# A change to a kernel

A Trainium2 kernel in raw Bass. Each change is traced through the code before it is run; then its result is given, and at the end why.

## The inputs

From the reference program:

~~~python
D_MODEL = 1024
BATCH = 1
SEQ = 256
DEPTH = 1
N_META = 16
RET_HEADS = 8
RET_QK_DIM = 128
RET_V_DIM = 128
RET_CHUNK = 128
ROPE_BASE = 10000.0
LRU_WIDTH = D_MODEL
LRU_BLOCKS = 4
LRU_BLOCK = LRU_WIDTH // LRU_BLOCKS
CONV_WIDTH = 4
LRU_C = 8.0
FFN_HIDDEN = ((8 * D_MODEL // 3 + 255) // 256) * 256
RET_QK = RET_HEADS * RET_QK_DIM
RET_V = RET_HEADS * RET_V_DIM
IN_COLS = 2 * RET_QK + 2 * RET_V + 2 * LRU_WIDTH + 2 * D_MODEL
NORM_EPS = 1e-6
CHUNK = 64
D_MIX = D_MODEL
D_MLSTM = D_MIX // 2
N_MLSTM_HEADS = 4
DH_MLSTM = D_MLSTM // N_MLSTM_HEADS
CONV_W = 4
D_GMLP = D_MIX - D_MLSTM
N_GMLP_GROUPS = 8
DG_GMLP = D_GMLP // N_GMLP_GROUPS
GMLP_BLOCK = 128
D_IN = 4 * D_MLSTM + 2 * N_MLSTM_HEADS + 2 * D_GMLP
N_EXPERT_GROUPS = 4
EXPERTS_PER_GROUP = 8
N_EXPERTS = N_EXPERT_GROUPS * EXPERTS_PER_GROUP
TOP_K = 2
D_FF_EXPERT = 512
MOE_BLOCK = 128
EPS = 1e-6
_drawn_inputs = setup_inputs
def setup_inputs(seed=0):
    out = dict(first_inputs(seed))
    for name, value in second_inputs(seed + 1).items():
        if name != "x":
            out[name + "_2"] = value
    return out
def setup_inputs(seed=0):
    import zlib
    import numpy as np
    out = dict(_drawn_inputs(seed))
    spreads = {}
    factors = {'lru_ba': 64.0,
     'lru_bx': 44.841,
     'b_igate_2': 64.0,
     'g_mlstm_out_2': 12.014,
     'g_gmlp_v_2': 49.28,
     'b_spatial_2': 64.0,
     'g_gmlp_out_2': 11.611,
     'b_router_group_2': 48.812,
     'b_router_expert_2': 24.703,
     'final_g_2': 8.382,
     'ffn_norm_w': 2.741,
     'norm2_g_2': 7.123}
    for name, (base, spread) in spreads.items():
        noise = np.random.default_rng([zlib.crc32(name.encode()), seed]).standard_normal(out[name].shape)
        drawn = base * np.exp(spread * noise) if base else spread * noise
        out[name] = __import__('jax').numpy.asarray(drawn.astype(out[name].dtype))
    for name, factor in factors.items():
        out[name] = (out[name] * factor).astype(out[name].dtype)
    return out
~~~

## The kernel

This version passes the check below. Parts that the changes do not touch are left out, as marked.

~~~python
from contextlib import ExitStack
import numpy as np
import concourse.bass as bass
from concourse import mybir
F32 = mybir.dt.float32
F32R = mybir.dt.float32r
ALU = mybir.AluOpType
ACT = mybir.ActivationFunctionType
AX = mybir.AxisListType
P = 128
D = 1024
KT = D // P
# ... lines 13 to 80 left out
        self.sem, self.n = sem, 0
# ... lines 82 to 109 left out
PROJ += [("vg", (1, 2), (0, 1), "AA"), ("qk0", (0, 1, 2, 3), (3, 3, 4, 4), ".D.D"),
         ("qk1", (0, 1, 2, 3), (0, 0, 1, 1), ".D.D"), ("ug", (1, 2), (3, 4), "AA"),
         ("vm", (1, 2), (0, 1), "AA"), ("so", (1, 2), (3, 4), "AA"),
         ("o20", (1, 2), (0, 1), "DD"), ("o21", (1, 2), (3, 4), "DD")]
NAMES = [p[0] for p in PROJ]
def weight_chunks(io):
    w1, w2 = io["w_in"][0], io["w_in_2"][0]
    order = [8, 4, 9, 5, 0, 1, 2, 3, 6, 7, 14, 15, 10, 11]
    out = [(w1, 0, KT, 512 * c, 512) for c in order]
    out += [(w1, 0, KT, 512 * c, 512) for c in (12, 13)]
    out += [(io["w_branch_lru"][0], 0, KT, 512 * n, 512) for n in range(2)]
    out += [(io["w_branch_ret"][0], 0, KT, 512 * n, 512) for n in range(2)]
    out += [(io["w_out"][0], 0, KT, 512 * n, 512) for n in range(2)]
    for j in range(7):
        n = 512 if j < 5 else 256
        if j < 6:
            out.append((io["w_ffn_in"][0], 0, KT, 512 * j, n))
        if j == 5:
            out.append((io["w_ffn_in"][0], 0, KT, FH + 512 * j, n))
        if j:
            out.append((io["w_ffn_out"][0], 4 * (j - 1), 4 if j < 6 else 2, 0, 1024))
        if j < 5:
            out.append((io["w_ffn_in"][0], 0, KT, FH + 512 * j, n))
    out += [(w2, 0, KT, c, 512) for c in (2568, 0, 512, 2056, 1024, 1536)]
    out += [(io["w_out_2"][0], 0, KT, 512 * n, 512) for n in range(2)]
    return out
def build(nc, io, out):
    with ExitStack() as ctx:
        def sb(name, shape, dt=F32):
            return ctx.enter_context(nc.sbuf_tensor(name, shape, dt))
        def sem(name):
            return ctx.enter_context(nc.semaphore(name))
# ... lines 142 to 148 left out
        wif = R[:, 0, 2112:2176].rearrange("p (k n) -> p k n", k=KT)
# ... lines 150 to 153 left out
        sml = R[:, 5, 2048:2176]
        psum = [ctx.enter_context(nc.psum_tensor(f"pb{i}", [P, 512], F32)) for i in range(8)]
        sb("lead_in", [P, 8])
        with ExitStack() as cut:
# ... lines 158 to 160 left out
            wide_h, wide_l = sbr("ah", [P, KT, TT + NM]), sbr("al", [P, KT, TT + NM])
            ah, al = wide_h[:, :, NM:NM + TT], wide_l[:, :, NM:NM + TT]
            bh, bl = sbr("bh", [P, KT, T]), sbr("bl", [P, KT, T])
# ... lines 164 to 168 left out
        wh8, wl8 = sb("wh8", [P, 2, KT, 4], F32R), sb("wl8", [P, 2, KT, 4], F32R)
# ... lines 170 to 174 left out
        def reg(i, cols=None, n=None):
            v = R[:, i, :]
            return v[:, 0:cols].rearrange("p (a b) -> p a b", a=n) if n else v
        def flat(v):
            return v.rearrange("p a b -> p (a b)")
        X = reg(0, 2048, 2)
# ... lines 181 to 183 left out
        XS = reg(2, 2048, 2)
# ... lines 185 to 189 left out
        x32 = st[:, 2, 256:512].rearrange("p (k m) -> p k m", k=KT)
        cT, rT, iT = reg(3, 8 * TT, 8), reg(8, 8 * TT, 8), reg(9, 8 * TT, 8)
        aT, tT = reg(4, 8 * TT, 8), reg(2, 8 * TT, 8)
        dec = reg(7)[:, 0:H1 * TT].rearrange("p (a b) -> p a b", a=H1)
        kT, qT, V = reg(1, 8 * TT, 8), reg(6, 2048, 8), reg(5, 2048, 2)
        O, GR, GA, GB = reg(3, 2048, 2), reg(8, 2048, 2), reg(5, 2048, 2), reg(2, 2048, 2)
        LG = reg(4, 2048, 8)
        ssq = sml[:, 48:64].rearrange("p (t h) -> p t h", t=2)
        zf = iT[:, :, NM:TT]
        spl, nspl, tmp8, ttt = sml[:, 16:24], sml[:, 24:32], sml[:, 32:40], sml[:, 40:48]
        neg, tri = R[:, 8, 0:256], R[:, 8, 256:384]
        sel = R[0:4, 8, 384:896].rearrange("p (h m) -> p h m", h=4)
        gv, fnw = R[:, 8, 896:1408], R[:, 3, 0:1024]
        XO = reg(2, 2048, 2)
        wsp = R[:, 1, 1024:2048].rearrange("p (g s) -> p g s", g=8)
        sq = reg(7)[:, 1024:2048].rearrange("p (a b) -> p a b", a=2)
        qkT, cqT = R[:, 4, 0:8 * 259].rearrange("p (a b) -> p a b", a=8), reg(5, 2048, 8)
        VE = R[:, 6, 0:2 * 4 * 132].rearrange("p (t h d) -> p t h d", t=2, h=4)
        SO, UG = reg(7, 1024, 2), R[:, 7, 1024:2048].rearrange("p (a b) -> p a b", a=2)
        VG = reg(1, 1024, 2)
        acol = sml[:, 64:80].rearrange("p (t x h) -> p t x h", t=2, x=2)
        WS = R[:, 3, 0:1024].rearrange("p (g t) -> p g t", g=8)
        Y = reg(2, 2048, 2)
        yss, vss, gss = sml[:, 80:88], sml[:, 88:90], sml[:, 90:106]
        xss = sml[:, 90:92]
        tab, c40 = R[:, 6, 1024:2048], R[0:1, 6, 2048:2088]
        xT = R[:, 7, 0:2048].rearrange("p (k t) -> p k t", k=8)
# ... lines 217 to 223 stand in the diff
            (0, 128), (128, 256), (256, 288), (288, 320), (320, 352), (352, 384), (384, 896), (896, 1024)))
        def rows(j):
            v = R[0:4, 9, 1024:2048] if j < 4 else R[0:4, 6, 1056:2080]
            return v.rearrange("p (j t) -> p j t", j=4)[:, j % 4, :]
        def gates2(i):
            return tmpb[:, i - 1, :]
        def prods(i):
            return st[:, i - 1, :]
        col, cuts, PAGE = {}, [], []
        for page, names in enumerate((ROWS0, ROWS1, ROWS2)):
            PAGE.append(sum(n for _, _, _, n in cuts))
            at = 0
            for name, n in names:
                col[name] = PAGE[page] + at
                cuts.append((name, page, at, n))
                at += n
        assert PAGE == [0, 8, P]
        n_page2 = at
# ... lines 242 to 245 left out
        g2rows = par[:, P + n_page2 + KT:P + n_page2 + 2 * KT]
# ... lines 247 to 257 left out
        s_sq, s_nv, s_np, s_xs, s_nt, s_nh, s_nl = (sem(n) for n in (
            "squares", "mean", "rstd", "x_scaled", "x_turned", "x_hi", "x_lo"))
        s_hi, s_lo, s_mm = sem("w_hi"), sem("w_lo"), sem("w_products")
        s_ea, s_ev = sem("out_by_act"), sem("out_by_dve")
        s_conv, s_gm, s_gate = (sem(n) for n in ("conv", "gate_products", "gates"))
        s_rbc, s_rbt, s_rb = (sem(n) for n in ("scales_wide", "scales_turned", "scales_rows"))
        s_sa, s_sc, s_sqr = sem("scan_act"), sem("scan_dve"), sem("scan_sqrt")
        s_qk = sem("qkT")
        s_hs, s_hd, s_ho, s_hc = (sem(n) for n in ("head_scores", "head_decayed", "head_out", "head_copied"))
        s_zg, s_zm, s_zh, s_zl = (sem(n) for n in ("z_gelu", "z_product", "z_hi", "z_lo"))
        s_on, s_op, s_og = sem("o_mean"), sem("o_rstd"), sem("o_gated")
        s_gt, s_gh, s_gl = sem("go_turned"), sem("go_hi"), sem("go_lo")
        s_m, s_mt, s_mh, s_ml = sem("mixed"), sem("mixed_turned"), sem("mixed_hi"), sem("mixed_lo")
        s_ft, s_fh, s_fl, s_h2 = (sem(n) for n in ("hidden_turned", "hidden_hi", "hidden_lo", "residual"))
        s_f1, s_f1a, s_f1p = sem("final_dve"), sem("final_squares"), sem("final_rstd")
        s_dn, s_xh, s_xl = sem("down_half"), sem("x_normed_hi"), sem("x_normed_lo")
        s_w8h, s_w8l, s_gif = sem("if_hi"), sem("if_lo"), sem("if_products")
        s_cq, s_cs = sem("qk_conv"), sem("qk_silu")
        s_ra, s_rd, s_rc, s_rr = sem("rows_act"), sem("rows_dve"), sem("rows_turned"), sem("rows_columns")
        s_wt, s_ws = sem("ws_turned"), sem("ws_masked")
# ... lines 278 to 284 stand in the diff
        s_ch, s_sg, s_hp, s_htp, s_ht = (sem(n) for n in ("chunk_used", "silu", "hidden", "hid_turned", "hidT"))
        s_ypa, s_ypd, s_cb, s_sw, s_swp, s_swt = (sem(n) for n in (
            "down_act", "down_dve", "combined", "sel_weights", "sel_turned", "swT"))
        s_pg, s_rx, s_rw, s_cf = (sem(n) for n in ("weight_positions", "route_exp_in", "route_weights", "route_flag"))
        s_keep, s_lf, s_lo_a, s_lo_d = (sem(n) for n in ("tokens_kept", "last_by_g", "last_by_act", "last_by_dve"))
        s_pl, s_f0 = sem("slots_places"), sem("first_slots")
        s_eid, s_ln, s_lp, s_la = sem("block_experts"), sem("last_dve"), sem("last_rstd"), sem("last_squares")
        chunks = weight_chunks(io)
        N0 = len(chunks)
        assert N0 == len(PROJ)
        parts = []
        for i, (_, _, kn, _, n) in enumerate(chunks):
            if i and NAMES[i] in COLUMNS:
                parts.append([(i, b, KT, P) for b in range(4)])
                continue
            step = 1024 // n if n < 1024 else 1
            ks = list(range(0, kn, step))
            if i >= N0 - 2:
# ... lines 303 to 316 left out
        USED, ACC, OUT, PRIOR, user = [], {}, {}, {}, {}
        n_mm, n_out = 0, {"A": 0, "D": 0}
        for c, (p, *_) in enumerate(pieces):
            name, tiles, banks, by = PROJ[p]
            q = PIECES[p].index(c)
            if p and name in COLUMNS:
                n_mm += 1
                ACC[name, q] = n_mm
            elif c == PIECES[p][-1] and banks:
                for i in tiles:
                    n_mm += 1
                    ACC[name, i] = n_mm
# ... lines 329 to 331 left out
            if c == PIECES[p][-1]:
                ACC[name] = n_mm
# ... lines 334 to 405 left out
        def sync(e):
# ... lines 407 to 416 left out
            for i, (w, k0, kn, c0, n) in enumerate(chunks):
                if i == 0:
                    continue
                if i >= NS:
                    e.wait_ge(s_lo, PIECES[i - NS][-1] + 1)
                    if NAMES[i - NS] in ("v0", "v1"):
                        e.wait_ge(s_mm, ACC[NAMES[i - NS], 0])
# ... lines 424 to 431 left out
                w, p, per, k0, kn = chunk_source(m)
                for j in range(2):
                    v = w[2 * p + j].rearrange("(p k) n -> p k n", k=per)[:, k0:k0 + kn, :]
                    e.dma_start(chunk_view(m)[:, j], v).then_inc(s_ring[chunk_slot(m)], 16)
            e.wait_ge(s_cq, 32)
            e.wait_ge(s_sp, 2)
            fixed(0, PAIRS[0])
            e.wait_ge(s_rc, 1)
            fixed(1, PAIRS[0])
            e.wait_ge(s_lo, PIECES[N0 - 3][-1] + 1)
            fixed(2, PAIRS[0])
            e.wait_ge(s_ms, 8)
            e.wait_ge(s_md, 7)
            fixed(3, PAIRS[0])
            e.wait_ge(s_lo, PIECES[N0 - 2][-1] + 1)
            fixed(4, PAIRS[0])
            e.wait_ge(s_lo, PIECES[N0 - 1][-1] + 1)
            fixed(5, PAIRS[0])
# ... lines 450 to 455 stand in the diff
            def experts(NQ, ms):
                which, used = [None, None], [None, None]
                for m in ms:
                    e.wait_ge(s_ch, m - NSLOT + 1)
                    w, p, per, k0, kn = chunk_source(m)
                    if 2 * p < NFIX:
                        fixed(m, NQ)
                        continue
                    if m % 6 == 0:
                        if p == NFIX // 2:
                            e.wait_ge(s_eid, 8)
                        for j in range(2):
                            which[j] = e.value_load(eid[0:1, 2 * p + j:2 * p + j + 1], min_val=0, max_val=NE - 1)
                            used[j] = e.value_load(live[0:1, 2 * p + j:2 * p + j + 1], min_val=0, max_val=1)
                    if m == 6 * NQ - 1:
                        for r, landed in enumerate((s_ring[chunk_slot(m)], s_tail)):
                            for j in range(2):
                                v = w[bass.ds(which[j], 1)].rearrange("a (p k) n -> p (a k) n", k=per)[:, k0 + r:k0 + r + 1, :]
# ... lines 474 to 504 left out
        def gpsimd(e):
# ... lines 506 to 509 left out
            for i in range(3):
                m = SPAN[i][1]
                e.wait_ge(s_nv, i + 1)
                power(sml[0:m, i:i + 1], m).then_inc(s_np, 1)
# ... lines 514 to 517 left out
            for dst, src in (
# ... lines 519 to 524 left out
                    (g2rows, io["norm2_g_2"].rearrange("a (p k) -> p (a k)", k=KT))):
                e.dma_start(dst, src).then_inc(s_c, 16)
            e.wait_ge(s_gm, 16)
            e.dma_start(reg(7)[:, 0:H1 * TT], io["dec"]).then_inc(s_dec, 16)
# ... lines 529 to 532 left out
            power(sml[:, 1:3]).then_inc(s_np, 1)
# ... lines 534 to 537 left out
                e.dma_start(dst, src).then_inc(s_c2, 16)
            for a in range(2):
                for at, n, name in ((0, 4, "w_router_group_2"), (4, 32, "w_router_expert_2")):
                    e.dma_start(wr[:, a, :, at:at + n], io[name][0][a * 512:(a + 1) * 512, :].rearrange(
                        "(k p) n -> p k n", p=P)).then_inc(s_wr, 16)
            e.wait_ge(s_f1, 3)
            power(sml[:, 108:110]).then_inc(s_f1p, 1)
            e.wait_ge(s_f1, 6)
            power(sml[:, 1:3]).then_inc(s_f1p, 1)
            e.wait_ge(s_vn, 1)
            power(vss).then_inc(s_vp, 1)
            e.wait_ge(s_y, 3)
            power(gss).then_inc(s_yp, 1)
            for x in range(2):
                e.wait_ge(s_y, 9 + 6 * x)
                power(yss[:, 4 * x:4 * x + 4]).then_inc(s_yp, 1)
            e.wait_ge(s_y, N_YN)
            e.dma_start(tab, io["place"]).then_inc(s_c3, 16)
# ... lines 556 to 561 stand in the diff
        def tensor(e):
            def turn(o, i, n):
                return e.transpose(o, i, ident[0:n, 0:n])
            def triple(o, x, kk, a, b, h, l, start, stop):
                e.matmul(o, x[0][:, kk, a:b], l, start=start, stop=False)
                e.matmul(o, x[1][:, kk, a:b], h, start=False, stop=False)
                return e.matmul(o, x[0][:, kk, a:b], h, start=False, stop=stop)
            def banks_free(p):
                for i in PROJ[p][1]:
                    if PRIOR.get((NAMES[p], i)):
                        e.wait_ge(*PRIOR[NAMES[p], i])
            def piece(name, c, x, whole):
                p = NAMES.index(name)
                _, tiles, banks, _ = PROJ[p]
                _, k0, kn, n = pieces[c]
                first, last = c == PIECES[p][0], c == PIECES[p][-1]
                h, l = cut_view(wh, c), cut_view(wl, c)
                e.wait_ge(s_lo, c + 1)
                for i, b in zip(tiles, banks):
# ... lines 581 to 589 left out
                    if last or i == 2:
                        t.then_inc(s_mm, 1)
            def meta_values(name):
# ... lines 593 to 596 left out
                for k in range(KT):
                    for j in range(4):
                        t = e.matmul(psum[b][32 * j:32 * j + 32, 0:P], x32[:, k, :], w[:, k, j * P:(j + 1) * P],
                                     start=k == 0, stop=k == KT - 1)
                t.then_inc(s_mm, 1)
            def columns(name, q, x):
# ... lines 603 to 610 left out
                for k in range(KT):
                    e.matmul(o, l[:, k, :], x[0][:, k, :], start=k == 0, stop=False)
                    e.matmul(o, h[:, k, :], x[1][:, k, :], start=False, stop=False)
                    t = e.matmul(o, h[:, k, :], x[0][:, k, :], start=False, stop=k == KT - 1)
                t.then_inc(s_mm, 1)
# ... lines 616 to 643 left out
            def lead(c):
                h, l = cut_view(wh, c), cut_view(wl, c)
                def low(b, j):
                    k = 2 * c + j
                    return e.matmul(psum[b][:, 0:TT], l[:, j, b * P:(b + 1) * P], ah[:, k, :], start=False, stop=k == KT - 1)
# ... lines 649 to 653 left out
                if c < 3:
# ... lines 655 to 662 left out
                    t.then_inc(s_mm, 1)
                    return
                e.wait_ge(s_nl, KT)
                e.wait_ge(s_lo, c + 1)
                for b in range(4):
# ... lines 668 to 670 left out
                    t.then_inc(s_mm, 1)
# ... lines 672 to 828 left out
            for j in range(7):
# ... lines 830 to 856 left out
                if 0 < j < 6:
                    for q, c in enumerate(cs):
# ... lines 859 to 862 left out
                        t.then_inc(s_mm, 1)
                        if j == 5 and q == 1:
                            hidden_turn(5)
                if j == 6:
                    e.wait_ge(s_lo, cs[-1] + 1)
                    for n in range(2):
                        for q, c in enumerate(cs):
                            for i in range(2):
                                t = down(q, c, i, n, False, c == cs[-1])
                            if n:
                                t.then_inc(s_mm, 1)
# ... lines 874 to 883 left out
            def if_gates():
# ... lines 885 to 887 left out
                for k in range(KT):
# ... lines 889 to 891 left out
                    t = e.matmul(o, wide(wh8, k), UC[0][:, k, 0:T], start=False, stop=k == KT - 1)
# ... lines 893 to 922 left out
            def m_values(h):
# ... lines 924 to 926 left out
                if h < 2:
                    e.wait_ge(s_one, 2)
# ... lines 929 to 989 left out
            banks_free(NAMES.index("o21"))
            for c in pieces_of("o21")[:2]:
                piece("o21", c, UB, False)
# ... lines 993 to 996 left out
            piece("o21", pieces_of("o21")[2], UB, False)
            x_turn("o20", 0, (2, 5))
            piece("o21", pieces_of("o21")[3], UB, False)
            def logits(k):
                for i in range(2):
                    t = e.matmul(psum[i][:, 0:36], xT[:, k, i * P:(i + 1) * P], wr[:, k // 4, k % 4, :], start=k == 0, stop=k == KT - 1)
# ... lines 1003 to 1005 left out
            logits(0)
            logits(1)
            for i in (1, 2):
                e.wait_ge(*OUT["o21", i])
                for b in (6, 7):
                    for j in range(2):
                        k = 4 + 2 * (b - 6) + j
                        t = turn(psum[b][:, j * 256 + (i - 1) * P:j * 256 + i * P], X[:, i - 1, k * P:(k + 1) * P], P)
                    if i == 2:
                        t.then_inc(s_nt, 2)
            for k in range(2, KT):
                if k >= 4:
                    e.wait_ge(*((s_nl, 21 + k) if k < 6 else (s_nh, 23 + k)))
                t = logits(k)
            t.then_inc(s_lg, 1)
            def keep(banks):
                for b in banks:
# ... lines 1023 to 1029 stand in the diff
            e.matmul(psum[1][:, 32:96].rearrange("p (a n) -> p a n", a=2), ONE,
                     CH[:, 0:1, :].broadcast_to([P, 2, 32]), start=True, stop=False)
# ... lines 1032 to 1038 stand in the diff
                def gather(g, kk):
                    b = 2 + kk % 2
                    if g == 0 and kk == 0:
                        for k in (0, 1):
                            o = psum[b][:, k * 256:(k + 1) * 256]
                            e.wait_ge(s_sel, 3)
                            e.matmul(o, XL[:, 0, k, :], SEL[:, 0, 0, :], start=True, stop=False)
                            e.matmul(o, XH[:, 0, k, :], SEL[:, 0, 0, :], start=False, stop=False)
                            e.wait_ge(s_sel, 5)
                            e.matmul(o, XH[:, 1, k, :], SEL[:, 0, 1, :], start=False, stop=False)
                            e.wait_ge(s_xl, 2)
                            t = e.matmul(o, XL[:, 1, k, :], SEL[:, 0, 1, :], start=False, stop=True)
                        t.then_inc(s_gx, 1)
                        return
                    e.wait_ge(s_sel, 5 * g + 5)
                    if kk >= 2:
                        e.wait_ge((s_xga, s_xgd)[kk % 2], 2 * g + 1)
                    elif g:
                        e.wait_ge(s_ypd, 2 * (2 * g - 1) - kk)
                    for k in (2 * kk, 2 * kk + 1):
                        for i in range(2):
                            for x in (XL, XH):
                                t = e.matmul(psum[b][:, (k % 2) * 256:(k % 2 + 1) * 256], x[:, i, k, :], SEL[:, g % 2, i, :],
                                             start=i == 0 and x is XL, stop=i == 1 and x is XH)
# ... lines 1063 to 1084 left out
                def whole(p, x, b):
# ... lines 1086 to 1088 left out
                    for kk in range(KT):
# ... lines 1090 to 1164 left out
                for p in pairs:
# ... lines 1166 to 1182 left out
                    if p % 2 and more:
                        gather(g, 0)
                        gather(g, 1)
                        hidden_turn(p)
                        gather(g, 2)
                        gather(g, 3)
                        combine(p - 1, 0)
                    else:
                        if p:
                            combine(p - 1, 0)
                        hidden_turn(p)
                    if p:
                        combine(p - 1, 1)
                    if p % 2 == 0:
                        weights_turn(p // 2)
                    if p == NQ - 1:
                        last_down(p)
                    elif halves(p, NQ):
# ... lines 1201 to 1207 stand in the diff
            over = e.value_load(flag[0:1, 0:1], min_val=0, max_val=1)
            with e.If(over == 1):
                experts(PAIRS[0], range(COMMON, PAIRS[0]))
            with e.Else():
                experts(PAIRS[1], range(COMMON, PAIRS[1]))
        def turn_bank(p, NQ):
            return 1 if p % 2 and p // 2 + 1 < NQ // 2 else 3
        def expert_tiles():
            SW, WCOL = R[:, 6, 512:1024].rearrange("p (i n) -> p i n", i=2), sml[:, 16:18]
            XG = R[:, 2, 0:2048].rearrange("p (k n) -> p k n", k=8)
            YH, YL = flat(bl)[:, 0:1024], flat(bl)[:, 1024:2048]
            HT = tmpb[:, 1, :].rearrange("p (k n) -> p k n", k=4)
            return sel2[:, :, :, :], selt[:, :, :], WCOL, XG, YH, YL, SW, tmpb[:, 0, :], HT
        def scalar(e):
            Copy = ACT.Copy
            def total(src, dst, m=P, w=D):
                return e.activation(square[0:m, 0:w], src, ACT.Square, accum_out=dst)
            state = [0]
            def hi():
# ... lines 1227 to 1235 left out
                if c >= NW:
                    e.wait_ge(s_mm, USED[c - NW])
                e.activation(cut_view(wh, c), ring_piece(c), Copy).then_inc(s_hi, 1)
            def two(g, dst, b, sem_in, sem_out):
                e.wait_ge(sem_in, g % 4 + 1)
                e.activation(dst, psum[b][:, :].rearrange("p (a b) -> p a b", a=2), Copy).then_inc(sem_out, 1)
            def norm_hi(k):
                e.wait_ge(s_nt, k + 1)
                e.activation(ah[:, k, :], psum[4 + k % 4][:, 0:TT], Copy, scale=pc("mix_norm_w", k)).then_inc(s_nh, 1)
            def x_hi(r, j0, b, dst, scale):
                e.wait_ge(s_nt, 8 * r + j0 + 2)
                for k in (j0, j0 + 1):
                    e.activation(dst[:, k, 0:T], psum[b][:, (k - j0) * T:(k - j0 + 1) * T], Copy,
                                 scale=pc(scale, k)).then_inc(s_nh, 1)
# ... lines 1250 to 1255 left out
            e.activation(den[:, 1:2], ident[:, 0:1], Copy)
# ... lines 1257 to 1270 left out
            def softplus(x):
                if x == 0:
                    e.wait_ge(s_spl, 1)
                    e.activation(tmp8, tmp8, ACT.Exp, scale=-1.0).then_inc(s_spa_, 1)
# ... lines 1275 to 1281 left out
            def v_out(c):
                b = PROJ[NAMES.index(f"v{c}")][2]
                for i in (1, 2):
                    e.wait_ge(s_mm, ACC[f"v{c}", i])
                    e.wait_ge(s_np, 3)
                    e.activation(V[:, i - 1, c * 512:(c + 1) * 512], psum[b[i - 1]][:, :], Copy,
                                 scale=sml[:, i:i + 1]).then_inc(s_ea, 1)
                e.wait_ge(s_mm, ACC[f"v{c}", 0])
                e.activation(vm[:, c, :], psum[b[2]][:, 0:P], Copy).then_inc(s_ea, 1)
            def head_out(h):
# ... lines 1292 to 1300 left out
                e.activation(O[:, :, h * P:(h + 1) * P], psum[b][:, 0:2 * P].rearrange("p (a b) -> p a b", a=2),
                             Copy).then_inc(s_hc, 1)
            def gate_out(name, dst, c, func, scaled=False):
                b = PROJ[NAMES.index(name)][2]
                for i in (1, 2):
                    e.wait_ge(s_mm, ACC[name, i])
                    e.activation(dst[:, i - 1, c * 512:(c + 1) * 512], psum[b[i - 1]][:, :], func,
                                 scale=sml[:, i:i + 1] if scaled else 1.0).then_inc(s_ea, 1)
            def decays(k):
# ... lines 1310 to 1314 left out
                e.activation(aT[:, k, :], rT[:, k, :], ACT.Exp, scale=nspl[:, k:k + 1]).then_inc(s_sa, 1)
                e.activation(tT[:, k, :], rT[:, k, :], ACT.Tanh, scale=spl[:, k:k + 1]).then_inc(s_sa, 1)
# ... lines 1317 to 1341 left out
            for k in range(KT):
# ... lines 1343 to 1371 left out
            def z_hi(k):
                e.wait_ge(s_zm, k + 1)
                e.activation(bh[:, k, :], zf[:, k, :], Copy).then_inc(s_zh, 1)
# ... lines 1375 to 1377 left out
            for k in range(KT):
# ... lines 1379 to 1419 left out
            def hidden_hi(j):
                nk = (512 if j < 5 else 256) // P
                for i in (1, 2):
                    e.wait_ge(s_ft, 2 * j + i)
                    e.activation(bh[:, 4 * (j % 2):4 * (j % 2) + nk, (i - 1) * P:i * P],
                                 psum[1 + i][:, 0:nk * P].rearrange("p (a c) -> p a c", a=nk), Copy).then_inc(s_fh, 1)
            for j in range(7):
                n = 512 if j < 5 else 256
                if j < 6:
# ... lines 1429 to 1435 left out
                    if j == 0:
                        e.wait_ge(s_np, 4)
                    for i in (1, 2):
                        e.wait_ge(s_mm, ACC[f"g{j}", i])
                        if j:
                            e.wait_ge(*OUT[f"up{j - 1}", i])
                        e.activation(gates2(i)[:, 0:n], psum[i - 1][:, 0:n], ACT.Silu, scale=sml[:, i:i + 1]).then_inc(s_ea, 1)
# ... lines 1443 to 1462 left out
            e.activation(wh8[:, :, :, :], wif_by_gate, Copy).then_inc(s_w8h, 1)
# ... lines 1464 to 1479 left out
            e.activation(rows(2), rows(2), ACT.Exp, scale=-1.0).then_inc(s_ra, 1)
# ... lines 1481 to 1486 left out
            e.activation(rows(0), rows(0), ACT.Exp, scale=-1.0).then_inc(s_ra, 1)
# ... lines 1488 to 1495 left out
            def y_hi(g, j0, b):
                e.wait_ge(s_yt, g + 1)
                for j in (j0, j0 + 1):
                    s_ = pc("g_mlstm_out_2", j) if j < 4 else pc("g_gmlp_out_2", j - 4)
                    t = e.activation(bh[:, j, :], psum[b][:, (j - j0) * 256:(j - j0 + 1) * 256], Copy, scale=s_)
# ... lines 1501 to 1505 left out
            for i in (1, 2):
                e.wait_ge(s_mm, ACC["vm", i])
                e.activation(VE[:, i - 1, :, 0:128], psum[i - 1][:, :].rearrange("p (h d) -> p h d", h=4),
                             Copy, scale=sml[:, i:i + 1]).then_inc(s_ea, 1)
# ... lines 1510 to 1518 left out
            gate_out("so", SO, 0, ACT.Sigmoid, True)
            for q in range(4):
                hi()
            y_hi(2, 0, 6)
            y_hi(3, 2, 7)
            for q in range(3):
                hi()
            for i in (1, 2):
                e.wait_ge(*OUT["o20", i])
                e.wait_ge(*((s_sq, 6) if i == 2 else (s_vs, 2)))
                total(X[:, i - 1, 0:512], sml[:, i:i + 1], w=512).then_inc(s_sq, 1)
            x_hi(3, 0, 2, xT, "norm2_g_2")
            x_hi(3, 2, 5, xT, "norm2_g_2")
            for i in (1, 2):
                e.wait_ge(*OUT["o21", i])
                e.wait_ge(s_sq, 6 + i)
                total(X[:, i - 1, 512:1024], xss[:, i - 1:i], w=512).then_inc(s_sq, 1)
            x_hi(3, 6, 7, xT, "norm2_g_2")
# ... lines 1537 to 1545 stand in the diff
            e.wait_ge(s_rx, 2)
            e.activation(c1[:, 14:16], c1[:, 14:16], ACT.Exp).then_inc(s_rt_a, 1)
            def experts(NQ, pairs):
                SEL, SELT, WCOL, XG, YH, YL, SW, HP, HT = expert_tiles()
                NG = NQ // 2
                def gather_out(g, kk):
                    e.wait_ge(s_gx, 4 * g + kk + 1)
                    for k in (2 * kk, 2 * kk + 1):
                        t = e.activation(XG[:, k, :], psum[2][:, (k % 2) * 256:(k % 2 + 1) * 256], Copy,
                                         scale=g2rows[:, k:k + 1])
                    t.then_inc(s_xga, 1)
                for p in pairs:
                    g = p // 2 + 1
                    more = g < NG
                    if p == 0:
                        gather_out(0, 0)
                        gather_out(0, 2)
                    e.wait_ge(s_ch, 6 * p + (3 if halves(p, NQ) else 2))
# ... lines 1564 to 1572 left out
                    for n in range(2):
                        e.wait_ge(s_ch, 6 * p + 5 + n if p == NQ - 1 else 6 * p + 6)
                        e.activation(YH[:, n * 512:(n + 1) * 512], psum[3 - n][:, :], Copy,
                                     scale=WCOL[:, p % 2:p % 2 + 1]).then_inc(s_ypa, 1)
            def last(NQ):
# ... lines 1578 to 1584 left out
                for i in range(2):
                    e.wait_ge(s_lf, 3 + i)
                    e.wait_ge(s_lp, i + 1)
                    e.activation(XO[:, i, 0:512], XO[:, i, 0:512], Copy, scale=sml[:, 110 + i:111 + i]).then_inc(s_lo_a, 1)
# ... lines 1589 to 1597 left out
        def vector(e):
            mult, add, sub = ALU.mult, ALU.add, ALU.subtract
            state = [0]
            def lo():
# ... lines 1602 to 1607 left out
                e.tensor_tensor(cut_view(wl, c), ring_piece(c), cut_view(wh, c), sub).then_inc(s_lo, 1)
            def two(g, dst, src, b, sem_in, sem_out):
                e.wait_ge(sem_in, g + 1)
                e.tensor_tensor(dst, psum[b][:, :].rearrange("p (a b) -> p a b", a=2), src, sub).then_inc(sem_out, 1)
            def mean(v, n):
                return e.tensor_scalar(v, v, 1.0 / n, EPS, mult, add)
            def norm_lo(k):
                e.wait_ge(s_nh, k + 1)
                e.scalar_tensor_tensor(al[:, k, :], psum[4 + k % 4][:, 0:TT], pc("mix_norm_w", k), ah[:, k, :], mult,
                                       sub).then_inc(s_nl, 1)
            def x_lo(r, j0, b, scale):
                e.wait_ge(s_nh, 8 * r + j0 + 2)
                for k in (j0, j0 + 1):
                    e.scalar_tensor_tensor(bc[:, k, :], psum[b][:, (k - j0) * T:(k - j0 + 1) * T], pc(scale, k), ac[:, k, :],
                                           mult, sub).then_inc(s_nl, 1)
# ... lines 1623 to 1656 left out
            def scales_wide():
                e.wait_ge(s_np, 3)
                for i in range(3):
                    m = SPAN[i][1]
                    e.tensor_copy(tmpb[0:m, 0, i * P:(i + 1) * P], sml[0:m, i:i + 1].broadcast_to([m, P])).then_inc(s_rbc, 1)
# ... lines 1662 to 1665 left out
            def meta_tokens():
                e.wait_ge(s_nl, KT)
                e.tensor_tensor(x32, ah[:, :, 0:32], al[:, :, 0:32], add).then_inc(s_x32, 1)
                e.wait_ge(s_x32, 1)
                e.tensor_tensor(x32, x32, RB[:, 0:32].unsqueeze(1).broadcast_to([P, KT, 32]), mult).then_inc(s_x32, 1)
# ... lines 1671 to 1674 left out
            def lin_out(k):
                n = f"lru{k // 4}"
                b = PROJ[NAMES.index(n)][2][k % 4]
                e.wait_ge(s_mm, ACC[n, k % 4])
# ... lines 1679 to 1703 left out
            def rotate(name, q):
                h = 4 * int(name[1]) + q
                b = PROJ[NAMES.index(name)][2][q]
                if name[0] == "q":
                    n, o = 2, qT[:, h - 1:h + 1, :]
                    x, w = (v.rearrange("p (h t) -> p h t", h=2) for v in (psum[b][:, :], tmpb[:, h // 2 % 2, :]))
                    c, s = (v[:, NM:TT].unsqueeze(1).broadcast_to([P, 2, T]) for v in (rotC, rotS))
# ... lines 1711 to 1715 left out
                e.wait_ge(s_mm, ACC[name, q])
# ... lines 1717 to 1801 left out
            def z_scale(k):
                n = f"lg{k // 4}"
                b = PROJ[NAMES.index(n)][2][k % 4]
                e.wait_ge(s_mm, ACC[n, k % 4])
# ... lines 1806 to 1811 left out
            def z_lo(k):
                e.wait_ge(s_zh, k + 1)
                e.tensor_tensor(bl[:, k, :], zf[:, k, :], bh[:, k, :], sub).then_inc(s_zl, 1)
            def o_norm(i):
# ... lines 1816 to 1820 left out
                e.tensor_tensor(o3, o3, ssq[:, i, :].unsqueeze(2).broadcast_to([P, 8, P]), mult).then_inc(s_og, 1)
                e.wait_ge(s_og, 2 * i + 1)
                e.tensor_tensor(GR[:, i, :], GR[:, i, :], O[:, i, :], mult).then_inc(s_og, 1)
            for k in range(KT):
# ... lines 1825 to 1833 left out
            def lru_branch(c):
                for i in (1, 2):
                    v = GB[:, i - 1, c * 512:(c + 1) * 512]
                    e.wait_ge(*OUT[f"gb{c}", i])
                    e.wait_ge(s_mm, ACC[f"bl{c}", i])
# ... lines 1839 to 1863 left out
            def ret_branch(c):
                for i in (1, 2):
                    v, g = (y[:, i - 1, c * 512:(c + 1) * 512] for y in (GB, GA))
                    e.wait_ge(*OUT[f"ga{c}", i])
                    e.wait_ge(s_mm, ACC[f"br{c}", i])
# ... lines 1869 to 1871 left out
            def residual(name, c):
                for i in (1, 2):
                    v = X[:, i - 1, c * 512:(c + 1) * 512]
                    e.wait_ge(s_mm, ACC[name, i])
# ... lines 1876 to 1896 left out
            def hidden_lo(j):
                nk = (512 if j < 5 else 256) // P
                for i in (1, 2):
                    at = (slice(None), slice(4 * (j % 2), 4 * (j % 2) + nk), slice((i - 1) * P, i * P))
                    e.wait_ge(s_fh, 2 * j + i)
                    e.tensor_tensor(bl[at], psum[1 + i][:, 0:nk * P].rearrange("p (a c) -> p a c", a=nk), bh[at],
                                    sub).then_inc(s_fl, 1)
            for j in range(7):
# ... lines 1905 to 1915 left out
                def products():
                    for _ in pieces_of(f"up{j}"):
                        lo()
                    for i in (1, 2):
                        e.wait_ge(s_mm, ACC[f"up{j}", i])
# ... lines 1921 to 1934 left out
            for c in range(2):
                e.wait_ge(*((s_mm, ACC["dn5"]) if c else (s_dn, 1)))
# ... lines 1937 to 1946 left out
            e.tensor_tensor(wl8[:, :, :, :], wif_by_gate, wh8[:, :, :, :], sub).then_inc(s_w8l, 1)
# ... lines 1948 to 1975 left out
            for i in range(2):
                e.tensor_copy(tmpb[:, 0, i * P:(i + 1) * P], ss[:, i:i + 1].broadcast_to([P, P])).then_inc(s_rbc, 1)
            e.memset(qkT[:, :, 0:3], 0.0).then_inc(s_one, 1)
            e.memset(VE[:, :, :, 128:129], 1.0).then_inc(s_one, 1)
            lo()
            def qk_out(g):
                n, q = f"qk{g // 2}", 2 * (g % 2) + 1
                e.wait_ge(s_mm, ACC[n, q])
                b = PROJ[NAMES.index(n)][2][q]
                e.tensor_tensor(qkT[:, 2 * g:2 * g + 2, 3:259], psum[b][:, :].rearrange("p (a b) -> p a b", a=2),
                                RB[:, 0:T].unsqueeze(1).broadcast_to([P, 2, T]), mult).then_inc(s_ev, 1)
            def conv_qk(k):
                e.wait_ge(*OUT[f"qk{k // 4}", k % 4 // 2 * 2 + 1])
                if k == 0:
                    e.wait_ge(s_one, 1)
# ... lines 1991 to 1995 left out
            def ws_mask(half):
                e.wait_ge(s_wt, half + 1)
                e.tensor_tensor(WS[:, 4 * half:4 * half + 4, :], psum[6 + half][:, :].rearrange("p (g t) -> p g t", g=4),
                                tri.rearrange("p (a t) -> p a t", a=1).broadcast_to([P, 4, P]), mult).then_inc(s_ws, 1)
# ... lines 2000 to 2026 left out
            e.scalar_tensor_tensor(rows(1), rows(1), 0.0, rows(2), ALU.min, sub).then_inc(s_rd, 1)
# ... lines 2028 to 2030 left out
            e.scalar_tensor_tensor(rows(5), rows(0), bif[:, 0:1], rows(4), add, sub).then_inc(s_rd, 1)
# ... lines 2032 to 2092 left out
            def normed(v, sums, n):
                g_ = v.shape[-1] // n
                for i in range(2):
                    o = v[:, i, :].rearrange("p (g c) -> p g c", g=g_)
                    e.tensor_tensor(o, o, sums[:, g_ * i:g_ * i + g_].unsqueeze(2).broadcast_to([P, g_, n]),
# ... lines 2098 to 2122 left out
            def y_lo(g, j0, b):
                e.wait_ge(s_yh, g + 1)
                for j in (j0, j0 + 1):
                    s_ = pc("g_mlstm_out_2", j) if j < 4 else pc("g_gmlp_out_2", j - 4)
                    t = e.scalar_tensor_tensor(bl[:, j, :], psum[b][:, (j - j0) * 256:(j - j0 + 1) * 256], s_, bh[:, j, :],
                                               mult, sub)
# ... lines 2129 to 2173 left out
            residual("o21", 1)
# ... lines 2175 to 2189 left out
            def wide(c, n):
                return c1[:, c:c + 2].unsqueeze(2).broadcast_to([P, 2, n])
            e.wait_ge(s_c, 112)
            e.wait_ge(s_lg, 1)
            e.wait_ge(s_np, 5)
# ... lines 2195 to 2202 left out
            e.tensor_tensor(D4, Lg, wide(0, 4), sub).then_inc(s_rx, 1)
# ... lines 2204 to 2209 left out
            step(e.tensor_scalar(B8, G8, 1.0, BIG, sub, mult))
            e.tensor_tensor(x4(A)[:, 0], x4(Le)[:, 0], B4[:, 0, :].unsqueeze(2).broadcast_to([P, 4, 8]), add)
            step(e.tensor_tensor(x4(A)[:, 1], x4(Le)[:, 1], B4[:, 1, :].unsqueeze(2).broadcast_to([P, 4, 8]), add))
            def first_max(oh, c):
                step(e.tensor_reduce(both(c), A, AX.X, ALU.max))
                step(e.tensor_tensor(oh, A, wide(c, 32), ALU.is_equal))
                flat_, run = oh.rearrange("p i n -> p (i n)"), M[:, 1].rearrange("p i n -> p (i n)")
                step(e.tensor_tensor_scan(run, COUNT32, flat_, 0.0, mult, add))
                step(e.scalar_tensor_tensor(flat_, run, 1.0, flat_, ALU.is_equal, mult))
            first_max(OH1, 6)
            step(e.scalar_tensor_tensor(A, OH1, -BIG, A, mult, add))
            first_max(OH2, 10)
            step(e.tensor_tensor(CH, OH1, OH2, add))
            assert route.n == N_CH
            e.tensor_tensor(both(14), both(10), both(6), sub).then_inc(s_rx, 1)
            CE, CI, BH, DD = M[:, 0, 0, :], M[:, 0, 1, :], M[:, 1, 0, :], M[:, 1, 1, :]
            CMP, EX = U.rearrange("p (e c) -> p e c", e=32), ONE[:, 0:32]
            RK, SUM, PV = psum[1][:, 0:64].rearrange("p (i n) -> p i n", i=2), M[:, 7], M[:, 2]
# ... lines 2228 to 2236 stand in the diff
            iota = IOTA[:, 0:256]
            def select(g):
                q, slot = pg[0], iota if g else IOTA[:, 1:257]
                if g:
                    e.tensor_scalar(q, c1[:, 0:4], -256.0 * g, None, add).then_inc(s_sel, 1)
                e.wait_ge(s_sel, 5 * g + 1)
                if g >= 2:
                    e.wait_ge(s_gx, 4 * (g - 1))
                for i in range(2):
                    s1 = SEL[:, g % 2, i, :]
                    e.tensor_scalar(s1, slot, q[:, i:i + 1], None, ALU.is_equal).then_inc(s_sel, 1)
                    e.wait_ge(s_sel, 5 * g + 2 * i + 2)
                    e.scalar_tensor_tensor(s1, slot, q[:, 2 + i:3 + i], s1, ALU.is_equal, add).then_inc(s_sel, 1)
            def select_weights(g):
                q = pg[1]
                if g:
                    e.wait_ge(s_swp, g)
                e.tensor_scalar(q, c1[:, 0:4], -256.0 * g, None, add).then_inc(s_pg, 1)
# ... lines 2255 to 2269 left out
            def block_experts():
                ef = R[0:1, 6, 2088:2088 + 40 - NFIX]
                for r, (at, n) in enumerate(((0, 12), (12, 12), (24, 10))):
                    cmp = R[0:1, 6, 1024:1024 + 32 * n].rearrange("p (b e) -> p b e", b=n)
                    if r:
                        e.wait_ge(s_eid, 2 * r)
                    e.tensor_tensor(cmp, c40[0:1, NFIX + at:NFIX + at + n].unsqueeze(2).broadcast_to([1, n, 32]),
                                    CI[0:1, :].rearrange("p (a n) -> p a n", a=1).broadcast_to([1, n, 32]),
                                    ALU.is_ge).then_inc(s_eid, 1)
                    e.wait_ge(s_eid, 2 * r + 1)
                    e.tensor_reduce(ef[:, at:at + n], cmp, AX.X, add).then_inc(s_eid, 1)
                e.wait_ge(s_eid, 6)
                e.tensor_scalar(eid[:, NFIX:40], ef, float(NE - 1), None, ALU.min).then_inc(s_eid, 1)
                e.tensor_scalar(live[:, NFIX:40], ef, float(NE - 1), None, ALU.is_le).then_inc(s_eid, 1)
            def first_slots():
                OH0 = M[:, 7, 0, 0:4 * FIRST].rearrange("p (a i e) -> p a i e", a=2, i=2)
                N4, V4 = (M[:, 7, 1, 2 * FIRST * a:2 * FIRST * (a + 1)].rearrange("p (i e) -> p i e", i=2) for a in range(2))
                e.scalar_tensor_tensor(N4, RK[:, :, 0:FIRST], 1.0, row(OWN64)[:, :, 0:FIRST], add, add).then_inc(s_f0, 1)
                e.wait_ge(s_f0, 1)
                e.scalar_tensor_tensor(V4, RK[:, :, 0:FIRST], float(CAP), N4, ALU.is_lt, mult).then_inc(s_f0, 1)
                e.wait_ge(s_f0, 2)
# ... lines 2291 to 2302 stand in the diff
            step(e.tensor_tensor_scan(EX[:, 1:32], ONE32[:, 0:31], CE[:, 0:31], 0.0, mult, add))
            e.tensor_tensor_scan(CI, ONE32, CE, 0.0, mult, add).then_inc(s_cf, 1)
            step(e.scalar_tensor_tensor(BH, EX, float(CAP), START, mult, add))
            gather_out(0, 1)
            e.wait_ge(s_cf, 1)
            e.tensor_scalar(flag[:, :], CI[:, 31:32], float(2 * PAIRS[1] - NFIX), None, ALU.is_gt).then_inc(s_cf, 1)
            step(e.tensor_tensor(DD, OWN, BH, mult))
            e.tensor_tensor(SUM, RK, row(BH), add)
            step(e.tensor_tensor(DD, OWN64, DD, sub))
            step(e.scalar_tensor_tensor(PV, RK, float(CAP), row(DD), ALU.is_lt, mult))
            step(e.tensor_tensor(PV, PV, SUM, add))
            OH = M[:, 4:6]
            step(e.tensor_tensor(OH, OH, PV.unsqueeze(1).broadcast_to([P, 2, 2, 32]), mult))
            step(e.tensor_reduce(c1[:, 0:4].rearrange("p (a i) -> p a i", a=2), OH, AX.X, add))
            assert route.n == N_POS
            e.wait_ge(s_rt_a, 1)
            e.tensor_reduce(both(4), E4, AX.X, add).then_inc(s_rw, 1)
# ... lines 2320 to 2343 left out
            def experts(NQ, pairs):
# ... lines 2345 to 2352 left out
                for p in pairs:
# ... lines 2354 to 2377 left out
                    for n in range(2):
                        e.wait_ge(s_ypa, 2 * p + n + 1)
                        e.scalar_tensor_tensor(YL[:, n * 512:(n + 1) * 512], psum[3 - n][:, :], WCOL[:, p % 2:p % 2 + 1],
                                               YH[:, n * 512:(n + 1) * 512], mult, sub).then_inc(s_ypd, 1)
# ... lines 2382 to 2438 left out
~~~

## The check

Each version is built for the chip and then run in the instruction-level simulator with its race detector on. The run must end, and the outputs must be finite and agree with the reference within bounds. A version can fail by a data race, a semaphore race, a deadlock, NaN or inf, wrong values, a read of memory that it has not written, or a refusal by the build. The simulator fills memory that was never written with NaN and refuses most reads of bytes that still belong to an earlier tile.

## Change 1, to the kernel above

~~~diff
--- before.py
+++ after.py
@@ -217,7 +217,7 @@
         ac, bc = (flat(v)[:, 0:KT * T].rearrange("p (k t) -> p k t", k=KT) for v in (wide_h, wide_l))
         XH = flat(wide_l)[:, 0:2048].rearrange("p (a k q) -> p a k q", a=2, k=KT)
         XL = flat(bh).rearrange("p (a k q) -> p a k q", a=2, k=KT)
-        XN = reg(7, 2048, 2).rearrange("p a (k q) -> p a k q", k=KT)
+        XN = reg(2, 2048, 2).rearrange("p a (k q) -> p a k q", k=KT)
         X8 = X.rearrange("p a (q k) -> p a k q", k=KT)
         COUNT32, COUNT4 = tab[:, 644:708], tab[:, 708:716]
         U, ONE, OWN, OWN64, START, ONE32, IOTA, ABOVE = (tab[:, a:b] for a, b in (
@@ -278,7 +278,7 @@
         s_ms, s_md, s_me, s_mo, s_my = (sem(n) for n in ("m_scores", "m_weights", "m_exp", "m_out", "m_scaled"))
         s_vs, s_vn, s_vp, s_sp, s_gy = (sem(n) for n in ("vg_squares", "vg_dve", "vg_rstd", "spatial", "gated"))
         s_y, s_yp, s_yt, s_yh, s_yl = (sem(n) for n in ("y_dve", "y_rstd", "y_turned", "y_hi", "y_lo"))
-        s_one = sem("ones")
+        s_one, s_xn = sem("ones"), sem("x_normed")
         s_x32, s_hm = sem("meta_tokens_fp32"), sem("head_meta_scores")
         s_lg, s_rt_d, s_rt_a, s_rk = sem("logits"), sem("route_dve"), sem("route_act"), sem("ranks")
         s_sel, s_gx, s_xga, s_xgd = sem("selected"), sem("gathered"), sem("gather_act"), sem("gather_dve")
@@ -450,6 +450,7 @@
             e.wait_ge(s_mm, ACC["o21"])
             fixed(6, PAIRS[0])
             fixed(7, PAIRS[0])
+            e.wait_ge(s_lg, 1)
             e.wait_ge(s_keep, 1)
             e.wait_ge(s_xl, 2)
             fixed(8, PAIRS[0])
@@ -556,6 +557,14 @@
             e.dma_start(c40, io["blocks"]).then_inc(s_c3, 16)
             e.wait_ge(s_nv, 6)
             power(sml[:, 1:3]).then_inc(s_np, 1)
+            e.wait_ge(s_mm, ACC["o21"])
+            e.wait_ge(s_np, 5)
+            for i in range(2):
+                e.tensor_tensor(XN[:, i], X8[:, i], sml[:, 1 + i:2 + i].unsqueeze(2).broadcast_to([P, KT, P]), ALU.mult).then_inc(s_xn, 1)
+            for i in range(2):
+                e.wait_ge(s_xh, i + 1)
+                e.wait_ge(s_xn, i + 1)
+                e.tensor_tensor(XL[:, i], XN[:, i], XH[:, i], ALU.subtract).then_inc(s_xl, 1)
             for i in range(2):
                 e.wait_ge(s_ln, i + 2)
                 power(sml[:, 110 + i:111 + i]).then_inc(s_lp, 1)
@@ -1023,7 +1032,7 @@
                     i, n = divmod(b, 2)
                     t = e.matmul(psum[4 + b][:, :], ident[:, :], X[:, i, n * 512:(n + 1) * 512], start=True, stop=False)
                 return t
-            keep((0, 1, 2))
+            keep((0, 1, 2, 3)).then_inc(s_keep, 1)
             CH = st[:, 0, :].rearrange("p (a i n) -> p a i n", a=8, i=2)[:, 6]
             e.wait_ge(s_rt_d, N_CH)
             e.wait_ge(s_c3, 32)
@@ -1032,7 +1041,6 @@
             e.matmul(psum[1][:, 32:64], U, CH[:, 1, :], start=False, stop=False)
             e.matmul(psum[1][:, 64:96], ONE, CH[:, 1, :], start=False, stop=True)
             e.matmul(psum[1][:, 0:32], U, CH[:, 0, :], start=True, stop=True).then_inc(s_rk, 1)
-            keep((3,)).then_inc(s_keep, 1)
             def experts(NQ, pairs):
                 SEL, SELT, WCOL, XG, YH, YL, SW, HP, HT = expert_tiles()
                 NG = NQ // 2
@@ -1201,7 +1209,7 @@
                         down(p, more)
                     else:
                         whole_down(p, more)
-            e.wait_ge(s_xh, 4)
+            e.wait_ge(s_xh, 2)
             e.wait_ge(s_xl, 1)
             experts(PAIRS[1], range(COMMON))
             e.wait_ge(s_cf, 2)
@@ -1537,9 +1545,6 @@
             e.wait_ge(s_np, 5)
             for i in range(2):
                 e.activation(XH[:, i], X8[:, i], Copy, scale=sml[:, 1 + i:2 + i]).then_inc(s_xh, 1)
-                if i == 0:
-                    e.wait_ge(s_lg, 1)
-                e.activation(XN[:, i], X8[:, i], Copy, scale=sml[:, 1 + i:2 + i]).then_inc(s_xh, 1)
             M = st[:, 0, :].rearrange("p (a i n) -> p a i n", a=8, i=2)
             e.wait_ge(s_rx, 1)
             e.activation(M[:, 3, :, 0:4], M[:, 3, :, 4:8], ACT.Exp).then_inc(s_rt_a, 1)
@@ -2228,9 +2233,6 @@
             tot = psum[1][:, 64:96]
             def row(v):
                 return v.rearrange("p (a n) -> p a n", a=1).broadcast_to([P, 2, 32])
-            def left_over(i):
-                e.wait_ge(s_xh, 2 * i + 2)
-                e.tensor_tensor(XL[:, i], XN[:, i], XH[:, i], sub).then_inc(s_xl, 1)
             SEL, SELT, WCOL, XG, YH, YL, SW, HP, HT = expert_tiles()
             S2 = R[:, 6, 0:256]
             pg = [sml[:, 4:8], sml[:, 24:28]]
@@ -2291,12 +2293,10 @@
                 e.tensor_tensor(OH0, M[:, 4:6, :, 0:FIRST], V4.unsqueeze(1).broadcast_to([P, 2, 2, FIRST]), mult).then_inc(s_f0, 1)
                 e.wait_ge(s_f0, 3)
                 e.tensor_reduce(pg[0].rearrange("p (a i) -> p a i", a=2), OH0, AX.X, add).then_inc(s_sel, 1)
-            left_over(0)
             e.wait_ge(s_rk, 1)
             e.memset(EX[:, 0:1], 0.0)
             first_slots()
             select(0)
-            left_over(1)
             step(e.tensor_tensor(CMP, tot.unsqueeze(2).broadcast_to([P, 32, 4]), ABOVE.rearrange("p (e c) -> p e c", e=32),
                                  ALU.is_gt))
             step(e.tensor_reduce(CE, CMP, AX.X, add))
~~~

### Trace

1. Hunks in order.
- H1: `XN` moves from `reg(7, 2048, 2)` to `reg(2, 2048, 2)`, columns 0:2048 of R row 2.
- H2: new semaphore `s_xn`.
- H3: sync gains `wait_ge(s_lg, 1)` before `fixed(8, ...)`.
- H4: gpsimd gains waits on `s_mm` and `s_np`, two multiplies into `XN` (+1 `s_xn`), two subtracts into `XL` (+1 `s_xl`).
- H5, H6: tensor issues all four `keep` banks (psum 4 to 7) before the rank matmuls; `s_keep` moves with them.
- H7: tensor waits `s_xh` 2 instead of 4.
- H8: scalar loses the `XN` activations and the `s_lg` wait.
- H9, H10: vector loses `left_over` and both calls, with the waits `s_xh` 2 and 4.

2. H4, legality. `XN`, `X8`, `sml` are views of R; `XL` of `bh`, `XH` of `wide_l`. All are SBUF, so no PSUM operand reaches GpSimd. Shapes are [128, 8, 128], and the broadcast of `sml[:, 1 + i:2 + i]` goes [128,1] to [128,1,1] to [128,8,128]. `XL` and `XH` come from `sbr`, whose definition is left out, so their dtype is not printed; whether GpSimd may write that dtype the Trainium skill does not say.

3. H4, input `X`. Is `X` final before the multiply? The chain is vector `residual("o21", 1)`, scalar `total(X[:, i - 1, 512:1024], ...)` after `wait_ge(*OUT["o21", i])`, then the mean on vector, then gpsimd `wait_ge(s_nv, 6)` and `power(sml[:, 1:3]).then_inc(s_np, 1)`. The mean lines (2175 to 2189) are left out. Counting `s_np`: three increments in the `range(3)` loop, the fourth at the first `power(sml[:, 1:3])`, the fifth here. The new `wait_ge(s_np, 5)` waits for gpsimd's own power to complete, which closes the read of `sml[:, 1:3]` and matches the scalar wait of the passing code.

4. H1, earlier users of row 2. `XS`, `tT`, `GB`, `Y` lie there. `Y` is the last: turned by tensor, counted by `s_yt`, consumed by `y_hi`/`y_lo` into `bh`/`bl`, which feed the `o20`/`o21` matmuls. Those matmuls need the turned `Y`, so `wait_ge(s_mm, ACC["o21"])` on gpsimd follows every turn of `Y`. The write of `XN` is closed on that side.

5. H1, later users of row 2. `XG = R[:, 2, 0:2048]` covers the same bytes as the new `XN`. `XG[:, k, :]` is columns 256k to 256k+256; `XN[:, 0]` is 0:1024, `XN[:, 1]` is 1024:2048. May a `gather_out` overwrite `XN` before the subtract has read it?
- Scalar `gather_out(0, 0)` waits `s_gx` 1 and writes k = 0, 1, columns 0:512. The `s_gx` increment sits on the last matmul of `gather(0, 0)`, behind `wait_ge(s_xl, 2)`.
- `s_xl` reaches 2 only when both subtracts have completed; each subtract i waits `s_xn` i+1. All four gpsimd accesses to `XN` are therefore done.
- `gather_out(0, 2)` waits `s_gx` 3; vector `gather_out(0, 1)` has its body left out, but copies a product issued after that same tensor wait.
`XO`, also row 2, is written in the last stage, after the experts. The overlap is closed by `wait_ge(s_xl, 2)`.

6. H4, write of `XL` over `bh`. The readers of `bh` are the `o20`/`o21` matmuls on `UB`. `ACC["o21"]` is the count at the last piece, and the Trainium skill, page "PSUM — Partial Sum Buffer", states that matmuls start and complete in program order. The explicit wait on `s_mm` covers all those reads. This replaces the order vector had through `s_lg`.

7. `s_xh` counts. Before: XH0 1, XN0 2, XH1 3, XN1 4. After: XH0 1, XH1 2. Gpsimd waits 1 then 2; tensor waits 2. Printed waiters all fit the new total of 2; any further waiter would be in unprinted lines. The two scalar activations have the same size and come from one queue that the PSUM page calls strict FIFO, so value 1 belongs to XH0. `XH` writes keep their place and their `s_np` 5 wait.

8. `s_xn` and `s_xl` at value 1. Two back-to-back gpsimd instructions each increment. Can the second meet the wait for 1? The Trainium skill, page "GPSIMD Engine Reference", says an instruction completes when all eight cores have finished reads and writes, and that a core starts N+1 after finishing its share of N. So N+1 cannot be whole before every core has done its share of N. The same page warns that consecutive Pool instructions are no barrier; the read of `XN[:, i]` is behind `s_xn`, and the other neighbours touch disjoint columns. Tensor's `wait_ge(s_xl, 1)` then guards `XL[:, 0]`, and 2 guards `XL[:, 1]`.

9. Removed `wait_ge(s_lg, 1)` on scalar. It kept the `XN` write off `xT` in row 7 until the logits had read it. `XN` has left row 7. The next scalar instruction waits `s_rx` 1, raised by vector after its own `wait_ge(s_lg, 1)`, so later scalar work is still behind the logits.

10. H3. Formerly `s_xl` 2 implied `s_lg` 1 and the end of reads of row 7. Now sync waits `s_lg` directly, so a DMA into row 7 follows the logits' reads of `xT`. `s_keep` and `s_xl` 2 cover the reads of `X` by tensor, by gpsimd, and by scalar's `XH` copies through `s_xh`. Did `s_xl` 2 imply other vector progress? It stood after `first_slots` and `select(0)`, and the old `s_keep` stood after the rank matmuls. In SBUF those stages use `st`, `tab` (row 6), `sml`, `sel2`. The destination of `fixed(8)` is left out; the printed waits name `X` and `xT` readers, and later chunks wait on `s_ch`.

11. H5, H6. `keep(3)` writes psum[7], last read by scalar `x_hi(3, 6, 7, ...)`, increments of `s_nh`. `x_hi` waits `s_nt` 8·3+6+2. `logits(k)` waits `s_nh` 23+k: 29 for k = 6, 30 for k = 7, the two activations reading bank 7 (24 from three earlier rounds, 25 to 28 from j0 = 0, 2). The keep matmul follows `logits(7)` on tensor, so bank 7 is free. Each keep has its own bank with `start=True`; bank 1 groups are unchanged.

12. Deadlock. Gpsimd needs `s_mm`, `s_np`, `s_xh`; scalar raises `s_xh` after `s_np` 5 with no wait on gpsimd's new work. Vector no longer waits on `s_xh`; its `gather_out(0, 1)` needs tensor, which needs `s_xl` from gpsimd, `s_sel` from vector's earlier `select(0)`. The later `s_ln` waits on gpsimd come after the new block. No cycle forms.

13. Values. `XL = X·rstd − XH` as before, both products in fp32; a last-bit difference is absorbed in the hi plus lo sum.

14. Weighing. No fault follows from the printed lines. The riskiest new access is `XN` sharing row 2 with `XG`, closed by `wait_ge(s_xl, 2)` inside `gather(0, 0)`. Open on unprinted lines are the destination of `fixed(8)` and the dtype of `XL` on GpSimd. The forecast is a pass.

Verdict before the run: it passes the check (chance of passing: 72 in 100).

### Result

The version passed the check. It also gave the right result on a Trainium2 chip.

## Why change 1 passed

A near version was refused by the build:

~~~text
ValueError: I-2249: Engine Pool is invalid for TensorScalarPtr instruction. Must be DVE. A scalar_tensor_tensor runs only on the Vector engine (DVE), and the compiler refuses the program. Use nc.vector.scalar_tensor_tensor
  line 2432, in kernel: build(nc, io, out)
  line 2411, in build: block.gpsimd(gpsimd)
  line 563, in gpsimd: e.scalar_tensor_tensor(XL[:, i], X8[:, i], sml[:, 1 + i:2 + i], XH[:, i], ALU.mult, ALU.subtract).then_inc(s_xl, 1)
~~~

From that version to this one:

~~~diff
--- before.py
+++ after.py
@@ -218,4 +218,5 @@
         XH = flat(wide_l)[:, 0:2048].rearrange("p (a k q) -> p a k q", a=2, k=KT)
         XL = flat(bh).rearrange("p (a k q) -> p a k q", a=2, k=KT)
+        XN = reg(2, 2048, 2).rearrange("p a (k q) -> p a k q", k=KT)
         X8 = X.rearrange("p a (q k) -> p a k q", k=KT)
         COUNT32, COUNT4 = tab[:, 644:708], tab[:, 708:716]
@@ -278,5 +279,5 @@
         s_vs, s_vn, s_vp, s_sp, s_gy = (sem(n) for n in ("vg_squares", "vg_dve", "vg_rstd", "spatial", "gated"))
         s_y, s_yp, s_yt, s_yh, s_yl = (sem(n) for n in ("y_dve", "y_rstd", "y_turned", "y_hi", "y_lo"))
-        s_one = sem("ones")
+        s_one, s_xn = sem("ones"), sem("x_normed")
         s_x32, s_hm = sem("meta_tokens_fp32"), sem("head_meta_scores")
         s_lg, s_rt_d, s_rt_a, s_rk = sem("logits"), sem("route_dve"), sem("route_act"), sem("ranks")
@@ -560,6 +561,9 @@
             e.wait_ge(s_np, 5)
             for i in range(2):
+                e.tensor_tensor(XN[:, i], X8[:, i], sml[:, 1 + i:2 + i].unsqueeze(2).broadcast_to([P, KT, P]), ALU.mult).then_inc(s_xn, 1)
+            for i in range(2):
                 e.wait_ge(s_xh, i + 1)
-                e.scalar_tensor_tensor(XL[:, i], X8[:, i], sml[:, 1 + i:2 + i], XH[:, i], ALU.mult, ALU.subtract).then_inc(s_xl, 1)
+                e.wait_ge(s_xn, i + 1)
+                e.tensor_tensor(XL[:, i], XN[:, i], XH[:, i], ALU.subtract).then_inc(s_xl, 1)
             for i in range(2):
                 e.wait_ge(s_ln, i + 2)
~~~

The change moves the remainder `XL = X·rstd − XH` from scalar and vector to GpSimd, so the first risk is which instruction that engine accepts. The near version used one fused `e.scalar_tensor_tensor(XL[:, i], X8[:, i], sml[:, 1 + i:2 + i], XH[:, i], ...)`, and the build refused it at I-2249: "Engine Pool is invalid for TensorScalarPtr instruction. Must be DVE". The rule comes from the message: `scalar_tensor_tensor` runs only on the Vector engine.

This version uses two `tensor_tensor` instructions for each `i`, with SBUF operands, and passes the scale as a broadcast tensor, so no pointer scalar is involved. The split needs the scratch `XN`, which brings two hazards.

- GpSimd reads back what it wrote. `e.wait_ge(s_xn, i + 1)` puts each subtract behind its multiply's completion, the wait that the Trainium skill, page "GPSIMD Engine Reference", prescribes where a Pool instruction reads partitions that a different core wrote in the preceding one.
- `XN` shares R row 2, columns 0:2048, with `Y` before it and `XG` after it. `wait_ge(s_mm, ACC["o21"])` follows the turns of `Y`. `wait_ge(s_xl, 2)` in `gather(0, 0)` holds back the first `s_gx` increment, and with it the printed writes of `XG`, until both subtracts have completed.

Versions without these waits: not run. The chip run also gave the right result.

The trace in hindsight. Step 9 is false for one instruction. The removed `wait_ge(s_lg, 1)` stood at `i == 0`, so the activation into `XH[:, 1]` was behind the logits and no longer is; only the work from `wait_ge(s_rx, 1)` on stays behind them. The logits read `xT` and `wr` and write `psum[0]` and `psum[1]`, none of which that activation names, and the checker found no race. Step 6 leaves out a printed reader of `bh`: vector's `y_lo` reads `bh[:, j, :]` to form `bl`.

Step 5 decided the ordering: `wait_ge(s_xl, 2)` closes the overlap of `XN` with `XG`. Step 2 checked memory space and shapes but never asked which instruction kinds GpSimd accepts, the point on which the near version was refused.

The result settles both open doubts: the build accepts GpSimd writing the dtype of `XL`, and the checker found no race at `fixed(8, ...)`.

Resting on left-out lines: step 3 (the mean behind `s_nv` 6), steps 4 and 6 (what `UB` holds), step 5 (vector's `gather_out`), step 10 (the destination of `fixed(8, ...)`), step 11 (the `s_nh` base of 24, inferred from `8 * r`), step 13 (the dtypes of `XN` and `XH`).

To carry over. When vector or scalar work moves to GpSimd, check each instruction kind against that engine: `scalar_tensor_tensor` is refused there, while here the `tensor_tensor` multiply with a broadcast operand and the `tensor_tensor` subtract build. If the split needs a scratch buffer, check the semaphore wait between GpSimd's write and its read, and the earlier and later users of those bytes.
